# A change to a kernel

A Trainium2 kernel in raw Bass. Each change is traced through the code before it is run; then its result is given, and at the end why.

## The inputs

From the reference program:

~~~python
D_MODEL = 1024
BATCH = 1
SEQ = 1024
DEPTH = 2
N_MIXERS = 2
EPS = 1e-6
A_EXPAND = 2
A_WIDTH = A_EXPAND * D_MODEL
A_CHUNK = 128
A_HEADS = 16
A_HEAD_DIM = A_WIDTH // A_HEADS
B_GROUPS = ((128, 1), (512, 4), (2048, 16))
B_N_GROUPS = len(B_GROUPS)
B_HEADS = 16
B_HEAD_DIM = 64
B_WIDTH = B_HEADS * B_HEAD_DIM
B_QKV = B_N_GROUPS * 3 * B_WIDTH
B_TOTAL_HEADS = B_N_GROUPS * B_HEADS
REL_BUCKETS = 32
REL_EXACT = 8
REL_MAX_DISTANCE = 1024
N_A_LAYERS = (DEPTH + 1) // 2
N_B_LAYERS = DEPTH // 2
NEG_INF = -1e30
DEPTH_2 = 1
N_META = 16
CHUNK = 128
PAD = CHUNK - N_META
HEAD_DIM = 64
SB_HEADS = 4
SB_W = SB_HEADS * HEAD_DIM
SSD_HEADS = 8
SSD_W = SSD_HEADS * HEAD_DIM
SSD_GROUPS = 2
SSD_STATE = 128
SSD_CONV = 4
SSD_CONV_DIM = SSD_W + 2 * SSD_GROUPS * SSD_STATE
HG_HEADS = 4
HG_DK = 64
HG_DV = 64
HG_W = HG_HEADS * HG_DV
D_MIX = SB_W + SSD_W + HG_W
D_FF = 4 * D_MODEL
TINY = 1e-30
_first_inputs = second_inputs
_narrow_inputs = second_inputs
def setup_inputs(seed=0):
    out = dict(first_inputs(seed))
    for name, value in second_inputs(seed + 1).items():
        if name != "x":
            out[name + "_2"] = value
    return out
def setup_inputs(seed=0):
    import zlib
    import numpy as np
    out = dict(_drawn_inputs(seed))
    spreads = {}
    factors = {'ssd_D_2': 29.437}
    for name, (base, spread) in spreads.items():
        noise = np.random.default_rng([zlib.crc32(name.encode()), seed]).standard_normal(out[name].shape)
        drawn = base * np.exp(spread * noise) if base else spread * noise
        out[name] = jnp.asarray(drawn.astype(out[name].dtype))
    for name, factor in factors.items():
        out[name] = (out[name] * factor).astype(out[name].dtype)
    return out
~~~

## The kernel

This version passes the check below. Parts that the changes do not touch are left out, as marked.

~~~python
from contextlib import ExitStack
import numpy as np
import concourse.bass as bass
import concourse.mybir as mybir
F32 = mybir.dt.float32
F32R = mybir.dt.float32r
ACT = mybir.ActivationFunctionType
ALU = mybir.AluOpType
AX = mybir.AxisListType
P = 128
T = 1024
D = 1024
KT = D // P
EPS = 1e-6
HALF = 512
class Stage:
# ... lines 17 to 30 left out
    def sem(self, name):
        self.used.append(self.nc.alloc_semaphore(f"{self.name}_{name}"))
        return self.used[-1]
    def sems(self, name, n):
        return [self.sem(f"{name}{i}") for i in range(n)]
# ... lines 36 to 50 left out
        self.eng, self.sem, self.base, self.n = eng, sem, 0, 0
# ... lines 52 to 59 left out
class Stream:
    def __init__(self, st, buffers):
        self.nc, self.raw, self.hi, self.lo, self.uses, self.ran = st.nc, [], [], [], [], []
        self.loaded, self.hi_done, self.lo_done, self.multiplied = [], [], [], []
        for b in range(buffers):
            self.buffer(st, b)
    def buffer(self, st, b):
# ... lines 67 to 69 left out
        for sems, name in ((self.loaded, "loaded"), (self.hi_done, "hi_done"), (self.lo_done, "lo_done"), (self.multiplied, "multiplied")):
            sems.append(st.sem(f"w_{name}{b}"))
        self.uses.append(0)
        self.ran.append(0)
    def drop(self):
        for t in (self.raw, self.hi, self.lo, self.loaded, self.hi_done, self.lo_done, self.multiplied, self.uses, self.ran):
# ... lines 76 to 80 left out
    def left(self, eng, b, n):
        wait(eng, self.multiplied[b], self.ran[b] + n)
    def load(self, sp, b, n, src, dst=None):
# ... lines 84 to 86 left out
    def split_hi(self, act, b, n, free=None):
        act.wait_ge(self.loaded[b], 16 * (self.uses[b] + n) + 16)
        wait(act, *(free or (self.multiplied[b], self.ran[b] + n)))
# ... lines 90 to 106 left out
META = 16
U_SQ, U_SK = 8, 10
A_HEADS = 16
# ... lines 110 to 127 left out
        return tuple(st.sb(part, [P, KT, HALF], F32R) for part in ("hi", "lo"))
# ... lines 129 to 138 left out
class Pairs:
    BLOCKS = ("a11", "s2", "s3", "a12", "s1", "a22", "s4")
    N = 7
    def __init__(self, st, slots, raws, spare):
# ... lines 143 to 145 left out
        self.first_in, self.second_in = st.sems("p_first", 2), st.sems("p_second", 2)
        self.summed, self.hi_done, self.lo_done, self.multiplied = (st.sem(f"p_{n}") for n in ("summed", "hi_done", "lo_done", "multiplied"))
# ... lines 148 to 153 left out
    def load(self, sp, j, one, two):
        wait(sp, self.lo_done, self.N * (j - 1))
# ... lines 156 to 168 left out
        self.nc.vector.tensor_tensor(first[:, 0:HALF], first[:, 0:HALF], self.spare[:, :], ALU.add).then_inc(self.summed, 1)
    def add_four(self, dve, j):
        first, second = self.raws[j % 2]
        dve.wait_ge(self.summed, 4 * j + 3)
        self.nc.vector.tensor_tensor(first[:, HALF:], first[:, HALF:], first[:, 0:HALF], ALU.add).then_inc(self.summed, 1)
    def split_hi(self, act, j, i):
        n, name = self.N * j + i, self.BLOCKS[i]
        if name in ("a11", "a12"):
            act.wait_ge(self.first_in[j % 2], 16 * (j // 2) + 16)
        elif name == "a22":
            act.wait_ge(self.second_in[j % 2], 16 * (j // 2) + 16)
        else:
            act.wait_ge(self.summed, 4 * j + {"s1": 1, "s3": 2, "s2": 3, "s4": 4}[name])
        wait(act, self.multiplied, n - self.slots + 1)
        self.nc.scalar.activation(self.hi[n % self.slots][:, :], self.source(j, i), ACT.Copy).then_inc(self.hi_done, 1)
    def split_lo(self, dve, j, i):
        n = self.N * j + i
        dve.wait_ge(self.hi_done, n + 1)
        self.nc.vector.tensor_tensor(self.lo[n % self.slots][:, :], self.source(j, i), self.hi[n % self.slots][:, :].bitcast(F32),
                                     ALU.subtract).then_inc(self.lo_done, 1)
    def products(self, out, n, block, start, ks=range(KT // 2)):
        b = n % self.slots
        for k in ks:
            cols = slice(k * P, k * P + P)
            for m, (wp, ap) in enumerate(((self.hi, block[0]), (self.lo, block[0]), (self.hi, block[1]))):
                last = self.nc.tensor.matmul(out, wp[b][:, cols], ap[:, k, :], start=start and k == 0 and m == 0,
                                             stop=k == KT // 2 - 1 and m == 2, skip_group_check=True)
        return last
def gmlp(nc, a, w, hi, lo, x_kept, inv, vhat, y_dram, vecs, tiles, ident, ones, yo, norms, blocks, y_of, over_w):
    H = A_HEADS
    x = yo
    first_half, second_half = slice(0, HALF), slice(HALF, T)
    halves = (first_half, second_half)
    with Stage(nc, "ag") as st:
        with Stage(nc, "ae") as early:
            acc, squares = early.sb("acc", [P, T]), [early.sb(f"sq{b}", [P, T]) for b in range(2)]
        y_early = half_tiles(nc, "ye")
        blocks = dict(blocks)
        for name in ("b11", "t2"):
            blocks[name] = tuple(st.sb(f"{name}_{part}", [P, KT // 2, HALF], F32R) for part in ("hi", "lo"))
        with Stage(nc, "al") as late:
            blocks["b22"] = tuple(late.sb(f"b22_{part}", [P, KT // 2, HALF], F32R) for part in ("hi", "lo"))
            gu, tg, th, sv = (late.sb(n, [P, T]) for n in ("gu", "tg", "th", "sv"))
        with Stage(nc, "ao") as outs:
            sq = [outs.sb(f"sq{b}", [P, HALF]) for b in range(2)]
            scr = outs.sb("scr", [P, 3 * T])
            y_next = tuple(outs.sb(f"y_{part}", [P, KT, HALF], F32R) for part in ("hi", "lo"))
        vst = st.sb("vst", [P, 2, 4, KT, P])
        first, second, spare, v = over_w
        pairs = Pairs(st, 4, ((w.raw[0], w.raw[1]), (first, second)), spare)
        stats = st.sb("stats", [P, KT * 4, 6])
        n2, n3 = inv[:, first_half], inv[:, second_half]
        ws = ident
        bs = cbt = st.sb("bs", [P, P])
        gain = st.sb("gain", [P, KT])
        ln_g = st.sb("ln_g", [P, H])
        ln_b = st.sb("ln_b", [P, H])
        mv = st.sb("mv", [P, KT, 2])
        sd = st.sb("sd", [P, KT])
        rms_col = st.sb("rms_col", [P, KT])
        inv_col = st.sb("inv_col", [P, KT])
        rstd = st.sb("rstd", [P, KT])
        shift = st.sb("shift", [P, KT])
        eps = st.sb("eps", [P, 1])
        bank = [st.ps(f"bank{i}", [P, HALF]) for i in range(8)]
        bx, by, bz, bw = (b[:, :] for b in bank[0:4])
        z, sg, cs, total = bank[0:4], bank[4:6], bank[6], bank[7]
        s_x = st.sems("x_in", KT)
        s_norms = st.sem("norms_in")
        s_gain, s_eps, s_cst, s_lnp, s_hi, s_lo, s_sq, s_acc, s_tot, s_rms, s_icol, s_irow = (
            st.sem(n) for n in ("gain_in", "eps_s", "cst_in", "lnp_in", "hi_s", "lo_s", "sq_s", "acc_s", "tot_s", "rms_s", "icol_s", "irow_s"))
        s_bin_v, s_bmm, s_bv, s_bout, s_xin, s_ev, s_ysq, s_yacc, s_ytot, s_yln, s_inv = (
            st.sem(n) for n in ("bv_in", "bv_mm", "bv_s", "bv_out", "x_again", "y_out", "ysq_s", "yacc_s", "ytot_s", "yln_s", "inv_s"))
        s_vmm, s_gelu, s_bn, s_mv, s_sd, s_rstd, s_shift = (st.sem(n) for n in ("vmm", "gelu_s", "bn_s", "mv_s", "sd_s", "rstd_s", "shift_s"))
        s_vst = st.sems("v_stored", 2)
        s_vin, s_win, s_bin, s_vn, s_sg, s_cbt, s_th, s_th1, s_th2, s_s, s_y, s_yout = (
            st.sem(n) for n in ("v_in", "ws_in", "bs_in", "vn_s", "sg_s", "cbt_s", "th_s", "th1_s", "th2_s", "s_read", "y_s", "y_stored"))
        s_xn, s_sums, s_bhi, s_blo = (st.sem(n) for n in ("xn_s", "sums_s", "block_hi", "block_lo"))
        s_x11, s_n, s_c11, s_c12, s_c21, s_c22, s_gu = (st.sem(n) for n in ("x11_s", "n_s", "c11_s", "c12_s", "c21_s", "c22_s", "gu_s"))
        s_late, s_yhi, s_ylo = (st.sem(n) for n in ("late_in", "yhi_s", "ylo_s"))
        block = st.block()
        passes = [(0, (0, 1, 2, 3)), (0, (7, 4, 5, 6))] + [(f, tuple(range(KT))) for f in range(1, 4)]
        v_units = [(f, ms, kp, pi) for pi, (f, ms) in enumerate(passes) for kp in range(4)]
        NV = len(v_units)
        v_pairs = NV // 2
        order, count = {}, 0
        for f, ms in passes:
            for m in ms:
                count += 1
                order[f, m] = count
        outs = [(h, c) for h in range(2) for c in range(KT)]
        NO = len(outs)
        n_all = v_pairs + NO
        quarter = {"b11": (slice(0, 4), first_half), "t2": (slice(0, 4), first_half), "t4": (slice(0, 4), first_half),
                   "t3": (slice(0, 4), second_half), "t1": (slice(0, 4), second_half),
                   "b21": (slice(4, 8), first_half), "b22": (slice(4, 8), second_half)}
        made_hi = ("b11", "t2", "b22", "t3", "b21", "t1", "t4")
        made_lo = ("b11", "t2", "b22", "t3", "t1", "b21", "t4")
        needs = {"t2": 4, "t3": 2, "t1": 6, "t4": 8}
        PRODUCTS = (("b11", bx, True), ("t2", by, True), ("t3", bz, True), ("b21", bx, False), ("t1", bw, True), ("t4", bz, False), ("b22", bw, False))
        def part_of(name, c):
            ks, cols = quarter[name]
            return x[:, ks.start + 2 * c:ks.start + 2 * c + 2, cols]
        def y_tiles(h, k):
            if h == 0:
                return (y_early, k) if k < KT else (y_of["mid"], k - KT)
            return (y_next, k) if k < KT else (y_early, k - KT)
        splits = [(0, k, 2) for k in range(0, H - 2, 2)] + [(0, H - 2, 1), (0, H - 1, 1)] + [(1, k, 2) for k in range(0, H, 2)]
        split_of = {(h, k + e): n for n, (h, k, ne) in enumerate(splits) for e in range(ne)}
        def y_split(n):
            h, k, ne = splits[n]
            tile, at = y_tiles(h, k)
            raw = y_of["raw"] if h == 0 else y_of["late"]
            return [t[:, at:at + ne, :] for t in tile], raw[:, k:k + ne, :]
        hot, far, table = scr[0:REL_BUCKETS, 0:BV], scr[0:B_HEADS, BV:2 * BV], scr[0:REL_BUCKETS, 2 * BV:2 * BV + 3 * B_HEADS]
        row = lambda t, j: bass.AP(t.tensor, j * P, [[0, P], [1, P]])
        @block.sync
        def _(sp):
            def load_v(u):
                f, ms, kp, pi = v_units[u]
                b, n = u % 2, u // 2
                w.load(sp, b, n, a["w_v"][4 * f:4 * f + 4, :, kp * 2 * P:(kp + 1) * 2 * P].rearrange("u p c -> p u c"),
                       w.raw[b][:, :].rearrange("p (u c) -> p u c", u=4))
            def load_x(k):
                sp.dma_start(x[:, k, :], a["x"][:, k, :]).then_inc(s_x[k], 16)
            def load_head(j):
                wait(sp, s_sg, j)
                sp.dma_start(v[:, :], vhat[j].rearrange("q m d -> q (m d)")).then_inc(s_vin, 16)
                sp.dma_start(ws[:, :], a["ws_t"][j]).then_inc(s_win, 16)
                wait(sp, s_s, 2 * j)
                sp.dma_start(bs[:, :], row(a["b_s"], j)).then_inc(s_bin, 16)
            def load_pair(j):
                u = 24 * (j // KT) + 2 * (j % KT)
                pairs.load(sp, j, a["w_ug"][u], a["w_ug"][u + 1])
            def load_out(b, n):
                w.load(sp, b, v_pairs + n, a["w_ug"][24 * b + 16 + outs[n][1]])
            sp.dma_start(gain[:, :], a["pre0"]).then_inc(s_gain, 16)
            load_x(0)
            load_v(0)
            load_x(1)
            load_v(1)
            for k in range(2, KT):
                load_x(k)
            sp.dma_start(ones, a["cst"][:, P:2 * P]).then_inc(s_cst, 16)
            sp.dma_start(ln_g[:, :], a["ln_g"].rearrange("(j p) -> p j", p=P), allow_slow_non_contiguous=True).then_inc(s_lnp, 16)
            sp.dma_start(ln_b[:, :], a["ln_b"].rearrange("(j p) -> p j", p=P), allow_slow_non_contiguous=True).then_inc(s_lnp, 16)
            for u in range(2, NV):
                load_v(u)
            for name, t in norms.items():
                sp.dma_start(t, a[name]).then_inc(s_norms, 16)
            for b in range(2):
                sp.wait_ge(w.lo_done[b], v_pairs)
            load_pair(0)
            for b in range(2):
                w.left(sp, b, v_pairs)
            sp.wait_ge(s_vst[0], 16)
            sp.wait_ge(s_vst[1], 16)
            load_head(0)
            load_pair(1)
# ... lines 328 to 336 stand in the diff
                        sp.wait_ge(s_vst[b], 32)
                if j == H - 1:
                    sp.wait_ge(pairs.lo_done, Pairs.N * (H - 1))
                    for b in range(2):
                        load_out(b, 0)
                if j:
                    load_head(j)
                    store_y(j - 1)
                if j + 2 < H:
                    load_pair(j + 2)
# ... lines 347 to 362 stand in the diff
            sp.wait_ge(s_norms, 16 * len(norms))
        @block.scalar
        def _(act):
            nc.scalar.preload_act_table_set(SQRT_SET)
            act.wait_ge(s_gain, 16)
            def part(k):
                act.wait_ge(s_x[k], 16)
                nc.scalar.activation(hi[:, k, :], x[:, k, :], ACT.Identity, scale=gain[:, k:k + 1]).then_inc(s_hi, 1)
            def square(k):
                wait(act, s_acc, max(1, k - 2) if k >= 2 else 0)
                nc.scalar.activation(squares[k % 2][:, :], x[:, k, :], ACT.Square).then_inc(s_sq, 1)
            def geluses(pi):
                f, ms = passes[pi]
                if f >= 2:
                    act.wait_ge(s_vst[f % 2], 16)
                    act.wait_ge(s_bn, 8 * (f - 1))
                for m in ms:
                    if m == ms[-1]:
                        w.left(act, 1, 2 * pi + 2)
                    else:
                        act.wait_ge(s_vmm, order[f, m] - pi)
                    nc.scalar.activation(vst[:, f % 2, :, m, :], bank[m][:, :].rearrange("p (j d) -> p j d", j=4),
                                         ACT.Gelu_apprx_tanh, scale=inv_col[:, m:m + 1]).then_inc(s_gelu, 1)
                if pi >= 1:
                    act.wait_ge(s_gelu, 8 * (f + 1))
                    act.dma_start(vhat[4 * f:4 * f + 4].rearrange("j q m d -> q j (m d)"),
                                  vst[:, f % 2, :, :, :].rearrange("p j m d -> p j (m d)")).then_inc(s_vst[f % 2], 16)
            def block_hi(name):
                for c in range(2):
                    act.wait_ge(*((s_sums, needs[name]) if name in needs else (s_xn, KT)))
                    if name == "b22":
                        act.wait_ge(s_vst[0], 32)
                        act.wait_ge(s_bn, 8 * 3)
                    nc.scalar.activation(blocks[name][0][:, 2 * c:2 * c + 2, :], part_of(name, c), ACT.Copy).then_inc(s_bhi, 1)
            w.split_hi(act, 0, 0)
            part(0)
            square(0)
            part(1)
            w.split_hi(act, 1, 0)
            square(1)
            for k in range(2, KT):
                part(k)
                if k == 5:
                    w.split_hi(act, 0, 1)
                square(k)
            w.split_hi(act, 1, 1)
            for u in range(3, NV):
                if u + 1 < NV:
                    w.split_hi(act, (u + 1) % 2, (u + 1) // 2)
                if u == 3:
                    act.wait_ge(s_eps, 1)
                    act.wait_ge(s_tot, 1)
                    nc.scalar.activation(rms_col[:, :], bank[4][:, 0:KT], ACT.Sqrt, bias=eps[:, :], scale=1.0 / D).then_inc(s_rms, 1)
                    act.wait_ge(s_tot, 2)
                    for h in range(2):
                        nc.scalar.activation(inv[:, halves[h]], bank[5 + h][:, :], ACT.Sqrt, bias=eps[:, :],
                                             scale=1.0 / D).then_inc(s_rms, 1)
                    nc.scalar.preload_act_table_set(GELU_SET)
                    act.wait_ge(s_icol, 1)
                if u == 13:
                    block_hi("b11")
                if u == 15:
                    block_hi("t2")
                if u == 17:
                    block_hi("b22")
                if u == NV - 1:
                    pairs.split_hi(act, 0, 0)
                    w.left(act, 0, v_pairs)
                    block_hi("t3")
                    pairs.split_hi(act, 0, 1)
                    pairs.split_hi(act, 0, 2)
                    block_hi("b21")
                    block_hi("t1")
                    pairs.split_hi(act, 0, 3)
                if u % 4 == 3:
                    geluses(v_units[u][3])
            def normalise(j):
                act.wait_ge(s_vin, 16 * j + 16)
                for m in range(KT):
                    last = nc.scalar.activation(v[:, m * P:m * P + P], v[:, m * P:m * P + P], ACT.Identity, bias=shift[:, m:m + 1],
                                                scale=rstd[:, m:m + 1])
                last.then_inc(s_vn, 1)
            def value(j):
                act.wait_ge(pairs.multiplied, Pairs.N * j + 4)
                wait(act, s_th2, j)
                if j == 0:
                    act.wait_ge(s_vst[1], 32)
                    act.wait_ge(s_bn, 8 * 4)
                nc.scalar.activation(gu[:, first_half], bx, ACT.Gelu_apprx_tanh).then_inc(s_c11, 1)
            def first_product(j):
                act.wait_ge(pairs.multiplied, Pairs.N * j + 1)
                wait(act, s_c12, j)
                nc.scalar.activation(n2, bx, ACT.Copy).then_inc(s_x11, 1)
            def value_late(j):
                act.wait_ge(s_c12, j + 1)
                nc.scalar.activation(gu[:, second_half], gu[:, second_half], ACT.Gelu_apprx_tanh).then_inc(s_gu, 1)
            def gate(j):
                act.wait_ge(s_c21, j + 1)
                wait(act, s_y, j)
                wait(act, s_yout, 16 * j)
                nc.scalar.activation(th[:, :], tg[:, :], ACT.Tanh, scale=-0.5).then_inc(s_th, 1)
            def y_upper(n):
                (y_hi, y_lo), raw = y_split(n)
                h, k, ne = splits[n]
                if h == 0:
                    act.wait_ge(s_y, k + ne)
                    act.wait_ge(pairs.multiplied, Pairs.N * (H - 1) + (2 if k < KT else 4))
                else:
                    act.wait_ge(s_late, 16 * (k // 4) + 16)
                    if k < KT:
                        act.wait_ge(pairs.multiplied, Pairs.N * H)
                    else:
                        w.left(act, 0, v_pairs + KT)
                nc.scalar.activation(y_hi, raw, ACT.Copy).then_inc(s_yhi, 1)
            w.left(act, 1, v_pairs)
            block_hi("t4")
            first_product(0)
            for i in range(4, 7):
                pairs.split_hi(act, 0, i)
            value(0)
            nc.scalar.preload_act_table_set(SQRT_SET)
            act.wait_ge(s_mv, 1)
            nc.scalar.activation(sd[:, :], mv[:, :, 1:2].rearrange("p m a -> p (m a)"), ACT.Sqrt, bias=eps[:, :]).then_inc(s_sd, 1)
            nc.scalar.preload_act_table_set(GELU_SET)
            pairs.split_hi(act, 1, 0)
            act.wait_ge(s_shift, 1)
            normalise(0)
            for i in range(1, 3):
                pairs.split_hi(act, 1, i)
            for j in range(1, H):
                last = j == H - 1
                pairs.split_hi(act, j, 3)
                value_late(j - 1)
                first_product(j)
                pairs.split_hi(act, j, 4)
                gate(j - 1)
                pairs.split_hi(act, j, 5)
                normalise(j)
                pairs.split_hi(act, j, 6)
                if last:
                    for n in range(4):
                        y_upper(n)
                value(j)
                if not last:
                    for i in range(3):
                        pairs.split_hi(act, j + 1, i)
                else:
                    for n in range(4, 7):
                        y_upper(n)
                    act.wait_ge(pairs.lo_done, Pairs.N * H)
                    for b in range(2):
                        w.split_hi(act, b, v_pairs)
                    y_upper(7)
            value_late(H - 1)
            gate(H - 1)
            nc.scalar.preload_act_table_set(EXP_LN)
            y_upper(8)
            def inverse(h):
                act.wait_ge(s_ytot, h + 1)
                nc.scalar.activation(inv[:, halves[h]], total[:, :], ACT.Ln, bias=eps[:, :], scale=1.0 / D).then_inc(s_yln, 1)
                act.wait_ge(s_yln, h + 1)
                nc.scalar.activation(inv[:, halves[h]], inv[:, halves[h]], ACT.Exp, scale=-0.5).then_inc(s_inv, 1)
            for n, (h, c) in enumerate(outs):
                w.split_hi(act, 0, v_pairs + n + 1)
                if n in (3, 4, 5, 6):
                    y_upper(9 + n - 3)
                if n == KT - 1:
                    for i in range(4):
                        y_upper(13 + i)
                w.split_hi(act, 1, v_pairs + n + 1)
                if n == KT:
                    inverse(0)
                nc.scalar.activation(yo[:, c, halves[h]], z[n % 4][:, :], ACT.Copy).then_inc(s_ev, 1)
                if c >= 2:
                    act.wait_ge(s_yacc, (KT - 2) * h + c - 1)
                elif h:
                    act.wait_ge(s_ytot, h)
                nc.scalar.activation(sq[c % 2][:, :], z[n % 4][:, :], ACT.Square).then_inc(s_ysq, 1)
            inverse(1)
        @block.tensor
        def _(pe):
            for u, (f, ms, kp, pi) in enumerate(v_units):
                b, n = u % 2, u // 2
                w.upper(pe, b, n)
                wk = [t[b][:, :].rearrange("p (u k f) -> p k u f", u=4, k=2) for t in (w.hi, w.lo)]
                if u == 0:
                    pe.wait_ge(s_hi, 1)
                    for m in ms:
                        nc.tensor.matmul(bank[m][:, :], hi[:, 0, m * P:m * P + P], wk[0][:, 0], start=True, stop=False)
# ... lines 552 to 575 left out
                last.then_inc(w.multiplied[b], 1)
# ... lines 577 to 596 left out
            for j in range(H):
                for i, (name, out, start) in enumerate(PRODUCTS):
                    n = Pairs.N * j + i
# ... lines 600 to 620 left out
                    last.then_inc(pairs.multiplied, 1)
                    if i == 0 and j:
                        gating(j - 1)
            gating(H - 1)
            def out(n, b, ks):
                h, c = outs[n]
                for k in ks:
                    pe.wait_ge(s_ylo, split_of[h, k] + 1)
                    (y_hi, y_lo), at = y_tiles(h, k)
                    ws_ = slice((k % KT) * P, (k % KT + 1) * P)
                    for m, (wp, yp) in enumerate(((w.hi, y_hi), (w.lo, y_hi), (w.hi, y_lo))):
                        last = nc.tensor.matmul(z[n % 4][:, :], wp[b][:, ws_], yp[:, at, :], start=(k == 0 and m == 0), stop=(k == H - 1 and m == 2),
                                                skip_group_check=True)
                if ks[-1] in (KT - 1, H - 1):
                    last.then_inc(w.multiplied[b], 1)
# ... lines 636 to 640 left out
            lower, upper = tuple(range(KT)), tuple(range(KT, H))
            for n in range(NO):
                if n < 4:
                    pe.wait_ge((s_c11, s_n, s_c21, s_c12)[n], (H, 2 * H, H, H)[n])
# ... lines 645 to 652 left out
                if n == 3:
                    pe.wait_ge(s_bin_v, 48)
                    pe.wait_ge(s_s, 2 * H)
                    pe.wait_ge(s_cbt, H)
# ... lines 657 to 663 left out
        def _(dve):
# ... lines 665 to 750 left out
            def done(n):
                dve.wait_ge(pairs.multiplied, n)
# ... lines 753 to 762 left out
            def difference(j):
                done(Pairs.N * j + 2)
                dve.wait_ge(s_x11, j + 1)
                nc.vector.tensor_tensor(n2, n2, by, ALU.subtract).then_inc(s_n, 1)
            def last_value(j):
                done(Pairs.N * j + 7)
# ... lines 769 to 777 left out
            def result(j):
                dve.wait_ge(s_th2, j + 1)
                dve.wait_ge(s_s, 2 * j + 2)
                nc.vector.tensor_tensor(y_of["raw"][:, j, :], th[:, first_half], sv[:, first_half], ALU.mult)
                nc.vector.tensor_tensor(th[:, second_half], th[:, second_half], sv[:, second_half], ALU.mult).then_inc(s_y, 1)
            def y_lower(n):
                (y_hi, y_lo), raw = y_split(n)
                dve.wait_ge(s_yhi, n + 1)
                nc.vector.tensor_tensor(y_lo, raw, y_hi.bitcast(F32), ALU.subtract).then_inc(s_ylo, 1)
            def sum_of_three(j):
                done(Pairs.N * j + 3)
                dve.wait_ge(s_n, 2 * j + 1)
                nc.vector.tensor_tensor(n3, bz, n2, ALU.add).then_inc(s_n, 1)
            def gate_late(j):
                done(Pairs.N * j + 5)
                dve.wait_ge(s_n, 2 * j + 2)
                nc.vector.tensor_tensor(tg[:, second_half], bw, n3, ALU.add).then_inc(s_c22, 1)
            def gate_early(j):
                done(Pairs.N * j + 6)
# ... lines 797 to 810 left out
            dve.wait_ge(s_sd, 1)
            nc.vector.reciprocal(rstd[:, :], sd[:, :]).then_inc(s_rstd, 1)
            dve.wait_ge(s_rstd, 1)
            nc.vector.scalar_tensor_tensor(shift[:, :], mv[:, :, 0:1].rearrange("p m a -> p (m a)"), -1.0,
                                           rstd[:, :], ALU.mult, ALU.mult).then_inc(s_shift, 1)
            pairs.add_second(dve, 1)
            pairs.add_lower(dve, 1)
            pairs.split_lo(dve, 1, 0)
            gate_early(0)
            pairs.add_three(dve, 1)
            pairs.split_lo(dve, 1, 1)
            pairs.split_lo(dve, 1, 2)
            for j in range(1, H):
                last = j == H - 1
                last_value(j - 1)
                pairs.split_lo(dve, j, 3)
                pairs.add_four(dve, j)
                pairs.split_lo(dve, j, 4)
                gates(j - 1)
                difference(j)
                pairs.split_lo(dve, j, 5)
                swish(j - 1)
                sum_of_three(j)
                pairs.split_lo(dve, j, 6)
                if not last:
                    pairs.add_second(dve, j + 1)
                times_value(j - 1)
                if not last:
                    pairs.add_lower(dve, j + 1)
                    pairs.split_lo(dve, j + 1, 0)
                    pairs.add_three(dve, j + 1)
                else:
                    for n in range(4):
                        y_lower(n)
                gate_late(j)
                if not last:
                    pairs.split_lo(dve, j + 1, 1)
                result(j - 1)
                gate_early(j)
                if not last:
                    pairs.split_lo(dve, j + 1, 2)
            for n in range(4, 7):
                y_lower(n)
            w.split_lo(dve, 0, v_pairs)
            last_value(H - 1)
            dve.wait_ge(s_sg, H)
            w.split_lo(dve, 1, v_pairs)
            y_lower(7)
            gates(H - 1)
            swish(H - 1)
            times_value(H - 1)
            result(H - 1)
            y_lower(8)
            for n, (h, c) in enumerate(outs):
                w.left(dve, 0, v_pairs + n + 1)
                w.split_lo(dve, 0, v_pairs + n + 1)
                if n in (3, 4, 5, 6):
                    y_lower(9 + n - 3)
                if n == KT - 1:
                    for i in range(4):
                        y_lower(13 + i)
                if n == 4:
                    dve.wait_ge(s_bin_v, 48)
                    for gr in range(3):
                        dve.wait_ge(s_bmm, gr + 1)
                        cols = slice(gr * VEC, (gr + 1) * VEC)
                        nc.vector.scalar_tensor_tensor(far[:, cols], bank[4 + gr][0:B_HEADS, 0:VEC], -1.0, far[:, cols],
                                                       ALU.mult, ALU.add).then_inc(s_bv, 1)
                w.left(dve, 1, v_pairs + n + 1)
                w.split_lo(dve, 1, v_pairs + n + 1)
                if 0 < c < KT - 1:
                    dve.wait_ge(s_ysq, KT * h + c + 1)
                    if c == 1:
                        nc.vector.tensor_tensor(inv[:, halves[h]], sq[0][:, :], sq[1][:, :], ALU.add).then_inc(s_yacc, 1)
                    else:
                        dve.wait_ge(s_yacc, (KT - 2) * h + c - 1)
# ... lines 887 to 893 stand in the diff
            pool.wait_ge(s_bv, 3)
            for gr in range(3):
                pool.dma_start(vecs[gr * B_HEADS:(gr + 1) * B_HEADS, :], far[:, gr * VEC:(gr + 1) * VEC]).then_inc(s_bout, 16)
            pool.wait_ge(s_bout, 48)
            for gr in range(3):
                for h in range(0, B_HEADS, 4):
# ... lines 900 to 905 stand in the diff
    with Stage(nc, "at") as st:
        q = st.sb("q", [P, T])
        k_ = st.sb("k", [P, T + 2 * WINDOW])
        v = st.sb("v", [P, T // P + 1, P])
        bias = [[[st.sb(f"bias{g}{h}{x}", [P, BIAS_WIDTH[g]]) for x in range(BIAS_TILES[g])] for h in range(2)] for g in range(3)]
        logit = [st.sb(f"logit{b}", [P, 2, 256]) for b in range(2)]
        p = [st.sb(f"p{b}", [P, 2, 256]) for b in range(2)]
        return q, k_, v, bias, logit, p
def dilated_attention(nc, a_in, w, hi, lo, x_kept, yo, over_yo, inv, inv_post, x_out, bias_dram, o_dram, lse_dram, lead, lead_sum, ident, ones, post, pre):
    turns = 3 * B_PAIRS
    tiles = T // P
    SUB = 12
    with Stage(nc, "da") as st:
        nvar, width = BIAS_TILES, BIAS_WIDTH
        q, k_, v, bias, logit, p = over_yo
        q_new = st.sb("q_new", [P, T])
        k_new = st.sb("k_new", [P, T])
        v_new = st.sb("v_new", [P, T + 2 * WINDOW])
        pt = [st.sb("pt0", [P, 512])]
        y = x_again = over_same_bytes(nc, "da_y", [P, KT, T])
        m = [st.sb(f"m{b}", [P, T]) for b in range(2)]
        sq = [st.sb(f"sq{b}", [P, T]) for b in range(2)]
        acc = st.sb("acc", [P, T])
        st.sb("y_rest", [P, 3 * T])
        raws = over_same_bytes(nc, "da_raws", [P, 3, T])
        w.buffer(st, 2)
        pt.append(st.sb("pt1", [P, 512]))
        st.sb("spare", [P, 2 * KT])
        eps = st.sb("eps", [P, 1])
        nmax = st.sb("nmax", [P, tiles, B_HEADS])
        pad = st.sb("pad", [P, 1])
        pair_max = st.sb("pair_max", [P, tiles, 2])
        den = st.sb("den", [P, 3, tiles, B_HEADS])
        o = st.sb("o", [P, tiles, P])
        before = st.sb("before", [P, tiles, P])
        rden = st.sb("rden", [P, tiles, 2])
        lse_old = st.sb("lse_old", [P, tiles, B_HEADS])
        lse_new = st.sb("lse_new", [P, tiles, B_HEADS])
        lnd = st.sb("lnd", [P, tiles, 2])
        top = st.sb("top", [P, tiles, 2])
        both = st.sb("both", [P, 2, tiles, 2])
        share = st.sb("share", [P, 2, tiles, 2])
        wsum = st.sb("wsum", [P, tiles, 2])
        lns = st.sb("lns", [P, tiles, 2])
        rsum = st.sb("rsum", [P, tiles, 2])
        gain = st.sb("gain", [P, KT])
        post2 = st.sb("post2", [P, KT])
        meta = st.sb("meta", [P, KT, META])
        msq = st.sb("msq", [P, KT, META])
        th = [q_new, k_new]
        ym, xsq, xacc = [t[:, 0:HALF] for t in th], [t[:, HALF:] for t in th], pt[0]
        ysq = [v_new[:, b * HALF:(b + 1) * HALF] for b in range(2)]
        yacc = o[:, :, :].rearrange("p m c -> p (m c)")
        z = [st.ps(f"z{h}", [P, HALF]) for h in range(2)]
        qk = [st.ps(f"qk{b}", [P, HALF]) for b in range(2)]
        tr = [st.ps(f"tr{b}", [P, HALF]) for b in range(2)]
        pv = [st.ps(f"pv{b}", [P, HALF]) for b in range(2)]
        s_piece, s_new = st.sems("piece", 2), st.sem("new")
        (s_qs, s_vt, s_vts, s_qk, s_max, s_exp, s_t, s_pt, s_pv, s_rden, s_o, s_keep, s_bias, s_odma, s_zero, s_l, s_ldma) = (
            st.sem(x) for x in ("qs", "vt", "vts", "qk_s", "max", "exp", "t", "pt_s", "pv_s", "rden_s", "o_s", "keep", "bias_s", "odma", "zero", "l", "ldma"))
        s_free, s_ident, s_eps, s_m, s_xp, s_hi, s_lo, s_sq, s_acc, s_tot, s_ln, s_inv, s_kept = (
            st.sem(x) for x in ("gate_read", "ident_in", "eps_s", "m_s", "xp", "hi_s", "lo_s", "sq_s", "acc_s", "tot_s", "ln_s", "inv_s", "kept"))
        s_lnd, s_share, s_lns, s_merge, s_before, s_stored, s_turned, s_yt = (
            st.sem(x) for x in ("lnd_s", "share_s", "lns_s", "merge", "before_in", "stored", "turned", "yt"))
        s_raw, s_th, s_gate, s_lse, s_y, s_hi2, s_lo2 = (st.sem(x) for x in ("gate_raw", "th_s", "gate_s", "lse_s", "y_s", "hi2_s", "lo2_s"))
        s_ym, s_yx, s_yhi, s_xsq, s_xacc, s_xtot, s_xln = (st.sem(x) for x in ("ym", "yx", "yhi", "xsq", "xacc", "xtot", "xln"))
        s_x, s_meta, s_mg, s_mhi, s_msq, s_ev, s_ysq, s_yacc, s_ytot, s_yln, s_ydone = (
            st.sem(x) for x in ("x_again", "meta_in", "meta_s", "meta_hi", "meta_sq", "y_out", "ysq_s", "yacc_s", "ytot_s", "yln_s", "ydone"))
        block = st.block()
        first = (qk, tr, pv)
        units = range(3, 24)
        use = lambda j: (j % 2, turns + j // 2)
        done = lambda eng, j: eng.wait_ge(w.multiplied[j % 2], w.ran[j % 2] + (j - 1) // 2)
        unit = lambda j: a_in["w_bo"][j] if j < 16 else a_in["w_bo"][j - 8] if j < 24 else a_in["w_in2"][(U_SQ, U_SK)[j - 24]]
        out_of = lambda j: ((j - 8) // KT, (j - 8) % KT)
        halves = [slice(h * HALF, h * HALF + HALF) for h in range(2)]
        gate_bank, out_bank, tr_bank = (z, pv), (z[0], z[1], pv[0], pv[1]), (tr[0], tr[1], qk[0], qk[1])
# ... lines 983 to 1097 left out
        def _(act):
# ... lines 1099 to 1170 left out
            def next_upper(k):
                act.wait_ge(s_yx, k + 1)
                nc.scalar.activation(hi[:, k, halves[0]], yo[:, k, halves[0]], ACT.Identity, scale=gain[:, k:k + 1]).then_inc(s_yhi, 1)
# ... lines 1174 to 1182 left out
            def split(j):
                if j == 4:
                    w.split_hi(act, *use(j), free=(s_piece[1], 3 * turns + 3))
                else:
                    w.split_hi(act, *use(j), free=(w.multiplied[j % 2], w.ran[j % 2] + (j - 3) // 2))
# ... lines 1188 to 1231 left out
        def _(pe):
# ... lines 1233 to 1352 left out
            for j in units:
                b = j % 2
                w.split(pe, *use(j))
                if j < 8:
# ... lines 1357 to 1363 left out
                    last.then_inc(w.multiplied[b], 1)
                elif j == 8:
                    w.split(pe, *use(9))
                    for k in range(KT):
                        pe.wait_ge(s_lo2, k + 1)
                        for b in range(2):
                            last = w.products(out_bank[b][:, :], b, hi, lo, halves[0], (k,))
                            if k == KT - 1:
                                last.then_inc(w.multiplied[b], 1)
                elif j > 9:
# ... lines 1374 to 1376 left out
                    w.products(out_bank[j % 4][:, :], b, hi, lo, halves[out_of(j)[0]]).then_inc(w.multiplied[b], 1)
# ... lines 1378 to 1387 left out
        def _(dve):
            nc.vector.memset(eps[:, :], EPS).then_inc(s_eps, 1)
            def add(k):
                nc.vector.tensor_tensor(m[k % 2][:, :], yo[:, k, :], inv[:, :], ALU.mult).then_inc(s_m, 1)
                dve.wait_ge(s_m, k + 1)
                nc.vector.scalar_tensor_tensor(yo[:, k, :], m[k % 2][:, :], post[:, k:k + 1], x_kept[:, k, :],
# ... lines 1394 to 1587 left out
            def next_lower(k):
                dve.wait_ge(s_yx, k + 1)
                dve.wait_ge(s_yhi, k + 1)
# ... lines 1591 to 1643 left out
META = 16
LM = T + META
# ... lines 1646 to 1648 left out
SB_HEADS, HD = 4, 64
# ... lines 1650 to 1842 left out
def projection_and_sticks(nc, a, w, hi, lo, inv, x, x_again, x_out, over_x, heads, hg, keep, table, cst, proj, conv, o_cat, ident, ones):
# ... lines 1844 to 1856 left out
    NS = len(steps)
    N = NS * SB_HEADS
# ... lines 1859 to 1862 left out
    in_slot = lambda c: range(first_slot + rest * c // N, first_slot + rest * (c + 1) // N) if 0 <= c < N else ()
    tok = lambda kt: (0, META) if kt == 0 else (META + (kt - 1) * P, P)
    neg_tri, neg_ones, neg, blocks = (cst[n] for n in ("neg_suffix", "neg_ones", "not_before", "block64"))
    with Stage(nc, "pr") as st:
# ... lines 1867 to 1877 left out
        late, late_in = slice(META + HALF, LM), slice(HALF, T)
# ... lines 1879 to 1911 left out
        s_gone, s_rawout, s_scaled = st.sems("gone", 2), st.sems("raw_out", 3), st.sem("scaled")
# ... lines 1913 to 1921 left out
        def drive(eng, piece, slot, phase):
            for p in range(6, first_slot):
                piece(p)
            for c in range(-1, N):
                slot(c)
            for k in range(n_phases):
                if k < 6:
                    slot(N + k)
# ... lines 1930 to 1935 left out
        def _(sp):
# ... lines 1937 to 1964 left out
            def piece(p):
# ... lines 1966 to 1969 left out
                if j == 1:
# ... lines 1971 to 1974 left out
                    if u == HI:
                        sp.wait_ge(s_zout, 48)
                        sp.wait_ge(s_pv, N)
# ... lines 1978 to 2011 left out
        def _(pool):
            for k in range(KT):
                wait(pool, s_xp, k - 1)
                nc.gpsimd.tensor_tensor(m[k % 2], x[:, k, late_in], inv[:, late], ALU.mult).then_inc(s_m, 1)
# ... lines 2016 to 2025 left out
        def _(act):
            nc.scalar.preload_act_table_set(EXP_LN)
            act.wait_ge(s_norm, 32)
            for k in range(KT):
                act.wait_ge(s_xp, k + 1)
                nc.scalar.activation(hi[:, k, late], x[:, k, late_in], ACT.Identity, scale=pre[:, k:k + 1]).then_inc(s_hi, 1)
                if k >= 2:
                    act.wait_ge(s_acc0, max(1, k - 2))
                nc.scalar.activation(sq[k % 2], x[:, k, late_in], ACT.Square).then_inc(s_sq, 1)
            act.wait_ge(s_eps, 1)
            act.wait_ge(s_tot, 1)
            nc.scalar.activation(inv[:, late], pb[:, :], ACT.Ln, bias=eps[:, :], scale=1.0 / D).then_inc(s_ln, 1)
            act.wait_ge(s_ln, 1)
            nc.scalar.activation(inv[:, late], inv[:, late], ACT.Exp, scale=-0.5).then_inc(s_inv, 1)
# ... lines 2040 to 2085 left out
            def slot(c):
                if c + 1 < N:
# ... lines 2088 to 2097 left out
                if 0 <= c < N:
# ... lines 2099 to 2146 left out
        def _(pe):
# ... lines 2148 to 2159 left out
            nc.tensor.matmul(pb[:, :], ones, total[:, late], start=True, stop=True).then_inc(s_tot, 1)
# ... lines 2161 to 2211 left out
            def slot(c):
                if c + 1 < N:
# ... lines 2214 to 2227 left out
                if 0 <= c < N:
# ... lines 2229 to 2238 left out
                if 1 <= c <= N:
# ... lines 2240 to 2242 left out
            def phase(k):
                if k >= n_phases:
                    return
                if k == 0:
                    pe.wait_ge(s_w, N)
# ... lines 2248 to 2252 left out
        def _(dve):
# ... lines 2254 to 2258 left out
            def add(k):
                dve.wait_ge(s_m, k + 1)
                nc.vector.scalar_tensor_tensor(x[:, k, late_in], m[k % 2], post[:, k:k + 1], x_again[:, k, late_in],
                                               ALU.mult, ALU.add).then_inc(s_xp, 1)
            def lower(k):
                dve.wait_ge(s_xp, k + 1)
                dve.wait_ge(s_hi, k + 1)
                nc.vector.scalar_tensor_tensor(lo[:, k, late], x[:, k, late_in], pre[:, k:k + 1], hi[:, k, late].bitcast(F32),
                                               ALU.mult, ALU.subtract).then_inc(s_lo, 1)
            def gather(k):
                dve.wait_ge(s_sq, k + 1)
                t = total[:, late]
# ... lines 2271 to 2383 left out
            def slot(c):
                if 0 <= c < N:
# ... lines 2386 to 2395 left out
                if c + 1 < N:
# ... lines 2397 to 2493 left out
def gated_recurrence(nc, proj, gain, cst, keep, count, rows, x, x_in, o_cat, hg, one):
    NL = LEVELS + 1
    with Stage(nc, "hg") as st:
# ... lines 2497 to 2522 left out
        s_raw, s_x, s_v0 = st.sems("raw_s", 2), st.sem("x_in"), st.sem("v0_in")
# ... lines 2524 to 2944 left out
def output_and_mlp(nc, a, w, hi, lo, hi_f, lo_f, inv, x, proj, conv, o_cat, keep, cst, first, out):
    tiles, quarters, pairs = T // P, 4, KT // 2
# ... lines 2947 to 2959 left out
    with Stage(nc, "om") as st:
# ... lines 2961 to 2989 left out
        s_o = st.sems("o_in", tiles)
# ... lines 2991 to 3076 left out
        def _(pe):
# ... lines 3078 to 3087 left out
            for n, u in enumerate(units):
# ... lines 3089 to 3115 left out
                last.then_inc(w.multiplied[b], 1)
# ... lines 3117 to 3210 left out
def build(nc, a, out):
# ... lines 3212 to 3220 left out
    y_dram = nc.dram_tensor("y_rows", [A_HEADS, P, HALF], F32).ap()
    where = constants()[1]
    late = where["neg_suffix"][0]
    total = sum(n for _, n in where.values())
    with Stage(nc, "all") as top:
# ... lines 3226 to 3231 left out
        y_of = {"mid": half_tiles(nc, "ym")}
        hi = top.sb("hi", [P, KT, LM], F32R)
        x_kept = over_same_bytes(nc, "x_kept", [P, KT, LM])[:, :, META:]
        blocks.update(block_tiles(nc, "bb", ("t1", "t4")))
        y_of["late"] = over_same_bytes(nc, "y_late", [P, A_HEADS, HALF])
# ... lines 3237 to 3241 left out
        y_of["raw"] = over_same_bytes(nc, "y_raw", [P, A_HEADS, HALF])
# ... lines 3243 to 3246 left out
        gmlp(nc, a, w, hi_t, lo_t, x_kept, inv_t, vhat, y_dram, vecs, tiles, ident, ones, yo, norms, blocks, y_of, over_w)
        with Stage(nc, "mixers") as st:
            shapes = dict.fromkeys(("dt", "a", "cum", "ecum", "wend", "elast"), [P, NCH, SSD_HEADS])
            shapes.update(dsk=[P, SSD_HEADS], gn=[P, 2 * GH * HD], state=[P, 2, GH * HD], eps=[P, 1], hg_state=[P, 2, P], hg_gn=[P, 4 * HD])
            x_again = dilated_attention(nc, a, w, hi_t, lo_t, x_kept, yo, over_yo, inv_t, inv[:, META:], x_dram, tiles, o_dram, lse_dram, lead,
                                        lead_sum[:, :], ident, ones, norms["post0"], norms["pre1"])
            c = st.sb("cst", [P, total - late])
            cst = {name: c[:, at - late:at - late + n] for name, (at, n) in where.items() if at >= late}
            cst.update(ident=ident, ones=ones)
            keep = {name: st.sb(name, shape).ap() for name, shape in shapes.items()}
            with Stage(nc, "hp") as hp:
# ... lines 3258 to 3262 left out
                projection_and_sticks(nc, a, w, hi, lo, inv, x, x_again, x_dram, over_x, heads, hg, keep, (c[:, :], a["cst"][:, late:total]), cst, proj, conv,
                                      o_cat, ident, ones)
                gated_recurrence(nc, proj, a["hg_gain"], cst, keep, FIRST, hi_f, x, x_dram, o_cat, hg, ones)
            output_and_mlp(nc, a, w, hi_t, lo_t, hi_f, x_kept, inv_t, x, proj, conv, o_cat, keep, cst, FIRST, out)
# ... lines 3267 to 3325 left out
~~~

## The check

Each version is built for the chip and then run in the instruction-level simulator with its race detector on. The run must end, and the outputs must be finite and agree with the reference within bounds. A version can fail by a data race, a semaphore race, a deadlock, NaN or inf, wrong values, a read of memory that it has not written, or a refusal by the build. The simulator fills memory that was never written with NaN and refuses most reads of bytes that still belong to an earlier tile.

## Change 1, to the kernel above

~~~diff
--- before.py
+++ after.py
@@ -328,9 +328,6 @@
             def store_y(j):
                 sp.wait_ge(s_y, j + 1)
                 sp.dma_start(y_dram[j], th[:, second_half]).then_inc(s_yout, 16)
-            def load_y(g):
-                sp.wait_ge(s_yout, 16 * (4 * g + 4))
-                sp.dma_start(y_of["late"][:, 4 * g:4 * g + 4, :], y_dram[4 * g:4 * g + 4].rearrange("j p t -> p j t")).then_inc(s_late, 16)
             for j in range(H):
                 if j == 7:
                     for b in range(2):
@@ -347,16 +344,9 @@
             for b in range(2):
                 load_out(b, 1)
             store_y(H - 1)
-            sp.wait_ge(pairs.multiplied, Pairs.N * (H - 1) + 6)
             for n in range(2, NO):
                 for b in range(2):
                     load_out(b, n)
-                if n < 6:
-                    load_y(n - 2)
-                if n == KT + 1:
-                    sp.wait_ge(s_ylo, len(splits))
-                for k in range(0, 2) if n == KT + 1 else range(n - KT, n - KT + 1) if n > KT + 1 else ():
-                    sp.dma_start(x_kept[:, k, :], a["x"][:, k, :]).then_inc(s_xin, 16)
             for b in range(2):
                 w.load(sp, b, n_all, a["w_qkv"][b])
             sp.wait_ge(s_xin, 16 * KT)
@@ -887,7 +877,10 @@
                         nc.vector.tensor_tensor(inv[:, halves[h]], inv[:, halves[h]], sq[c % 2][:, :], ALU.add).then_inc(s_yacc, 1)
         @block.gpsimd
         def _(pool):
-            pool.wait_ge(s_yout, 16 * H)
+            pool.wait_ge(pairs.multiplied, Pairs.N * (H - 1) + 6)
+            for g in range(4):
+                pool.wait_ge(s_yout, 16 * (4 * g + 4))
+                pool.dma_start(y_of["late"][:, 4 * g:4 * g + 4, :], y_dram[4 * g:4 * g + 4].rearrange("j p t -> p j t")).then_inc(s_late, 16)
             pool.dma_start(hot, a["hot"]).then_inc(s_bin_v, 16)
             pool.dma_start(far, a["far"]).then_inc(s_bin_v, 16)
             pool.dma_start(table, a["rel_bias"]).then_inc(s_bin_v, 16)
@@ -900,6 +893,9 @@
                     pool.dma_start(tiles[gr * B_HEADS + h:gr * B_HEADS + h + 4, :, :],
                                    bass.AP(vecs.tensor, (gr * B_HEADS + h) * VEC + P - 1, [[VEC, 4], [-1, P], [1, 2 * P]])).then_inc(s_bout, 16)
             pool.wait_ge(s_bout, 48 + 16 * 12)
+            pool.wait_ge(s_ylo, len(splits))
+            for k in range(KT):
+                pool.dma_start(x_kept[:, k, :], a["x"][:, k, :]).then_inc(s_xin, 16)
     w.passed((n_all, n_all), (n_all, n_all))
 BIAS_TILES, BIAS_WIDTH = (3, 2, 1), (256, 256, 128)
 def attention_tiles(nc):
~~~

### Trace

1. The diff, hunk by hunk.
- Hunk 1: `load_y(g)` leaves the sync queue. Touches `s_yout`, `s_late`, `y_of["late"]`, `y_dram`.
- Hunk 2: the sync queue loses the wait on `pairs.multiplied` for 7·15+6 = 111, the `load_y` calls at n = 2..5, the `s_ylo` wait and the eight `x_kept` loads on `s_xin`.
- Hunk 3: the gpsimd queue loses its first wait `s_yout >= 16 * H`. It gains the wait for 111 and four loads into `y_of["late"]`, each behind `s_yout >= 16 * (4 * g + 4)` and each adding 16 to `s_late`.
- Hunk 4: the gpsimd queue ends with `s_ylo >= len(splits)` and eight `x_kept` loads on `s_xin`.

2. Legality. The new DMAs are float32 DRAM to float32 SBUF, by the access patterns of the removed lines, with 128 partitions outermost on the SBUF side. Each late load has 128 × 4 = 512 runs of 2 KiB, 32 per DMA engine. The existing gpsimd `tiles` DMA has the same count, 4 × 128 runs. No memory or semaphore is added.

3. Are the writes into `y_of["late"]` and the reads of `y_dram` still ordered? `y_late` is laid over the same bytes as the tiles made before it, with `block_tiles(nc, "bb", ("t1", "t4"))` on the line above. In `PRODUCTS`, t1 is index 4 and t4 index 5, so their last uses end at counts 110 and 111. The wait for 111 stands first on gpsimd and covers both. On the source side, `store_y(j)` adds 16, and g = 0, 1, 2, 3 wait for 64, 128, 192, 256. `gate(j)` waits for `s_yout >= 16 * j` before `result(j)` raises `s_y`, so store j is issued only after store j−1 has landed. Each count therefore has one meaning, and the source is complete at each wait.

4. Does dropping `pool.wait_ge(s_yout, 16 * H)` release `hot`, `far` and `table` early? With g = 3 the loop waits for 16·16 = 256 = 16·H, directly before those three DMAs. The guard survives under another line.

5. How is `s_late` consumed? `y_upper` for h = 1 has `act.wait_ge(s_late, 16 * (k // 4) + 16)`. `splits` has 7 + 2 + 8 = 17 entries, and entries 9..16 have k = 0, 2, …, 14. The waits are 16, 16, 32, 32, 48, 48, 64, 64. ScalarE runs `y_upper(9 + n - 3)` at n = 3..6 and entries 13..16 at n = 7. The first wait is for 16 and then reads `raw[:, 0:2, :]`, which load g = 0 writes. The value 16 means "g = 0 landed" only if no other load can add to `s_late` meanwhile.

6. When are the four loads issued now? The count 111 needs product 5 of head 15. On ScalarE, trip j = 15 runs `gate(14)`, which waits for `s_yout >= 224`, before `pairs.split_hi(act, 15, 5)`. Product 5 needs that split. So when gpsimd passes the wait for 111, `s_yout` is at least 224, and the waits for 64, 128 and 192 pass at once. Loads g = 0, 1, 2 go out back to back, all adding to `s_late`, with no wait on `s_late` between them. Load g = 3 follows at `s_yout` = 256, after `result(15)`. ScalarE's first `s_late` wait comes later still, at n = 3 of the output loop. Nothing that ScalarE waits on before that first wait is downstream of any single load's completion.

7. Does queue order close it? The Trainium skill, "DMA: Bandwidth & Descriptors", states that each of the 16 engines posts its own +1. It warns that with two DMAs in flight on one semaphore, a wait for a multiple of 16 can pass before the earlier DMA has landed, because the later one's engines fill the count. Here engines 0..7 can finish g = 0 and g = 1, giving 16, while engines 8..15 are still writing g = 0. The waits for 32 and 48 are partial too. Only 64 is the total. The wait in `y_upper(9)` can be met by different increments.

8. What separated these loads before? On the sync queue, `load_y(n - 2)` followed `load_out(b, n)`, which calls `w.load` with index `v_pairs + n`. The body of `Stream.load` is left out, so its waits cannot be quoted. The printed lines show two `w.load` calls between consecutive `load_y` calls in the old order and none between loads g = 0, 1, 2 now. Whether those calls also ordered the increments of `s_late` cannot be settled from the printed lines. The finding of step 7 rests on the new code alone.

9. `x_kept` loads. `x_kept` lies over the same bytes as `lo`, and `y_late` is a further overlay in that group. The last reader of `y_late` is `y_lower(16)`, which brings `s_ylo` to 17, and gpsimd waits for 17 before the loads. `y_of["mid"]` is read by TensorE for h = 0, k ≥ 8, through buffer b = 1. Of TensorE's work, `y_upper(16)` waits only on `w.left(act, 0, v_pairs + KT)`, which covers buffer 0 of n = 7 and, by matmul order, everything before it, but not the b = 1 matmuls of n = 7. The old sync queue had also passed `load_out(b, 9)`. Whether `mid` shares bytes with `x_kept` depends on lines left out; it is allocated before `hi`, which points to separate bytes. This stays open as a lesser risk.

10. `s_xin`. Eight loads add 128, and the sync queue waits for `16 * KT` = 128, the full total. Any order of completion gives the same meaning.

11. Deadlock. Gpsimd waits on 111, `s_yout`, `s_bv` = 3, `s_bout` and `s_ylo` = 17. `s_yout` = 256 comes from `store_y(H - 1)`, issued on sync before the n ≥ 2 loop. `s_bv` comes from VectorE at n = 4, after `y_lower(10)`, which needs `s_late` ≥ 16, issued earlier on gpsimd. `s_bin_v` = 48 is also issued before gpsimd blocks on `s_bv`. `s_ylo` = 17 needs `s_late` = 64, already issued. No cycle forms.

12. Removing the wait for 111 from sync. The n ≥ 2 `load_out` calls write `w.raw`, which `pairs` borrows. `load_out(b, 0)` already stood behind `pairs.lo_done`, and the later loads follow it through `w.load`, whose waits are left out. TensorE reads the split tiles, not the raws, so the count 111 did not guard those bytes.

13. Weighing. The first fault met is on `s_late`: three loads are in flight on one semaphore on every schedule, and `act.wait_ge(s_late, 16)` in `y_upper(9)` can be met by increments of different loads. A stale read of `y_late` would be its consequence, and the `x_kept` question comes later and is only possible. The main uncertainty is step 8, since the old order also put four loads on one semaphore. The forecast is a semaphore race on `s_late`.

Verdict before the run: it fails with a semaphore race (chance of passing: 33 in 100).

### Result

The version failed with a semaphore race.

~~~text
SemaphoreRace: Activation (I-1284) waits for semaphore $180 ag_late_in >= 16, which can be met by Pool (I-6351) (incremented it to 16) and also by Pool (I-6357) (incremented it to 64): on hardware the wait may pass after either.
~~~

## Trying a fix

Step 7 found it: I-1284 is `y_upper`'s wait for 16 on `ag_late_in`; Pool's I-6351 and I-6357, likely loads of different groups, can each meet it. Pool needs to wait for `16 * g` before load g, which orders each load's increments after those already counted.

~~~diff
--- before.py
+++ after.py
@@ -880,4 +880,5 @@
             pool.wait_ge(pairs.multiplied, Pairs.N * (H - 1) + 6)
             for g in range(4):
+                wait(pool, s_late, 16 * g)
                 pool.wait_ge(s_yout, 16 * (4 * g + 4))
                 pool.dma_start(y_of["late"][:, 4 * g:4 * g + 4, :], y_dram[4 * g:4 * g + 4].rearrange("j p t -> p j t")).then_inc(s_late, 16)
~~~

Counts 16, 32, 48 and 64 now each mean that the groups up to that one have landed. Pool waits only on its own issued loads, so no cycle forms, and no semaphore or memory is added. `s_bin_v`, `s_bout` and `s_xin` are waited on by totals. The remaining risk is a memory race hidden behind this fault, on `y_late` or `x_kept`, because the left-out allocations settle which bytes they share; the printed waits seem to cover it. Chance of passing: 87 in 100.

The patched version passed the check.

The patched version differs only in the wait that orders the loads, so its pass bears out that their order on `s_late` was the fault; it was not run on a chip. The patch cures the fault and keeps all hunks of the change, but gives up the overlap of the four loads with each other. One phrase of the forecast is false: "`s_bin_v`, `s_bout` and `s_xin` are waited on by totals". `pool.wait_ge(s_bout, 48)` is partial, though it precedes the later DMAs on that queue.

## Why change 1 failed

A wait for at least a count is safe from an uncounted increment that is ordered after the wait, or after the increments that it counted. In the new loop nothing orders a later load after ScalarE's wait or after an earlier load's increments. The Trainium skill, "DMA: Bandwidth & Descriptors", gives the chip's finer form of the hazard: engines add their own +1. A chip could read stale rows (not run). Before the change two `load_out` calls stood between consecutive loads; the printed lines do not show whether they ordered the loads' increments.

The trace in hindsight. Steps 5 to 7 decided it: partial waits of 16, 32 and 48 on one semaphore with several loads in flight. Step 6 stressed loads g = 0, 1, 2, while the message's totals likely belong to g = 0 and g = 3, equally unordered. Step 13 says too much with "on every schedule": nothing orders the loads, but one may land before the next is issued. Step 8 rested on the left-out `Stream.load`; the result shows only that the new order leaves two of the loads unordered at that wait. Steps 3, 9 and 12 rested on left-out layout or waits. The `x_kept` lines doubted in step 9 stand unchanged in the patched version, so the check finds no race there; that settles nothing about the chip.

To carry over. When DMAs that share a completion semaphore are moved to another queue or gathered into one loop, list every wait below the full total and check whether each DMA that the wait does not count is ordered after that wait or after the increments that it counts; where it is not, the wait may be ambiguous, and adding such an order or giving each in-flight DMA its own semaphore cures that.
